# A change to a kernel

A Trainium2 kernel in Tile. Each change is traced through the code before it is run; then its result is given, and at the end why.

## The inputs

From the reference program:

~~~python
D_MODEL = 1024
BATCH = 1
SEQ = 1024
DEPTH = 2
DEC_BATCH = 8
DEC_SEQ = 8
PAST_LEN = 2048
PAGE_SIZE = 128
N_EVEN = (DEPTH + 1) // 2
N_ODD = DEPTH // 2
HEAD_DIM = 64
NORM_EPS = 1e-6
SC_DIM = D_MODEL // 2
SC_WIDTH = 3
RW_HEADS = (D_MODEL // 2) // HEAD_DIM
RW_DIM = RW_HEADS * HEAD_DIM
DECAY_LORA = 64
AAA_LORA = 64
GATE_LORA = 128
RW_SHIFT_W = 3 * RW_DIM + DECAY_LORA + AAA_LORA + GATE_LORA
RW_GN_EPS = 64e-5
IN0 = 3 * SC_DIM + RW_SHIFT_W
FOX_HEADS = (D_MODEL // 2) // HEAD_DIM
FOX_DIM = FOX_HEADS * HEAD_DIM
FOX_IN = 3 * FOX_DIM + FOX_HEADS
Q_BLOCK = 128
SSM_DIM = D_MODEL // 2
SSM_HEAD_DIM = 64
SSM_HEADS = SSM_DIM // SSM_HEAD_DIM
SSM_GROUPS = 2
SSM_STATE = 128
SSM_CONV = 4
SSM_CONV_DIM = SSM_DIM + 2 * SSM_GROUPS * SSM_STATE
SSD_CHUNK = 128
IN1 = FOX_IN + SSM_DIM + SSM_CONV_DIM + SSM_HEADS
FFN_HIDDEN = -(-8 * D_MODEL // (3 * 256)) * 256
kernel_name = 'hybrid_conv_rwkv7_fox_mamba2_step'
F32 = jnp.float32
~~~

The reference program's inputs, by name, type and shape:

~~~text
x_prompt: float32 [1, 1024, 1024]
x_sample: float32 [8, 8, 1024]
state_sc: float32 [1, 8, 2, 512]
state_shift: float32 [1, 8, 1792]
state_wkv: float32 [1, 8, 8, 64, 64]
cache_k: float32 [1, 160, 128, 8, 64]
cache_v: float32 [1, 160, 128, 8, 64]
cache_logf: float32 [1, 160, 128, 8]
state_ssm_conv: float32 [1, 8, 3, 1024]
state_ssm: float32 [1, 8, 8, 64, 128]
page_table: int32 [8, 16]
norm_mix: float32 [2, 1024]
norm_ffn: float32 [2, 1024]
norm_final: float32 [1024]
w_in0: float32 [1, 1024, 3328]
sc_conv_w: float32 [1, 3, 512]
rw_mu: float32 [1, 1792]
rw_w0: float32 [1, 512]
rw_w2: float32 [1, 64, 512]
rw_a0: float32 [1, 512]
rw_a2: float32 [1, 64, 512]
rw_g2: float32 [1, 128, 512]
rw_k_k: float32 [1, 512]
rw_k_a: float32 [1, 512]
rw_r_k: float32 [1, 8, 64]
rw_ln_w: float32 [1, 512]
rw_ln_b: float32 [1, 512]
w_out0: float32 [1, 1024, 1024]
w_in1: float32 [1, 1024, 3088]
fox_f_bias: float32 [1, 8]
ssm_conv_w: float32 [1, 4, 1024]
ssm_conv_b: float32 [1, 1024]
ssm_dt_bias: float32 [1, 8]
ssm_a_log: float32 [1, 8]
ssm_d: float32 [1, 8]
ssm_norm_w: float32 [1, 512]
w_out1: float32 [1, 1024, 1024]
w_gate: float32 [2, 1024, 2816]
w_up: float32 [2, 1024, 2816]
w_down: float32 [2, 2816, 1024]
~~~

## The kernel

This version passes the check below. Parts that the changes do not touch are left out, as marked.

~~~python
from contextlib import ExitStack, nullcontext
from itertools import chain, islice
import math
import numpy as np
import concourse.bass as bass
import concourse.tile as tile
from concourse import mybir
F32 = mybir.dt.float32
F32R = mybir.dt.float32r
I32 = mybir.dt.int32
AF = mybir.ActivationFunctionType
ALU = mybir.AluOpType
PSUM = bass.MemoryType.PSUM
DRAM = bass.MemoryType.DRAM
AX = mybir.AxisListType.X
P = 128
D = 1024
KT = 8
TP = 1024
NB = 8
LS = 8
NS = NB * LS
T = TP + NS
HP = 512
PAST = 2048
NPG = PAST // P
NF = 22
GH = 2
EPS = 1e-6
GN_EPS = 64e-5
CDEC = math.exp(-0.5)
NEG = -1e30
RATE = (5.5, 6, 1.8, 1.8, 1)
QY = 2
VY = 3
CF = (3, 6)
class Half:
    def __init__(self, i, smp, segs):
        self.i, self.segs = i, segs
# ... lines 40 to 45 stand in the diff
        return slice(self.g0, self.g0 + self.W)
    def pieces(self, lo, hi):
        for a, h, c in self.segs:
            b = a + (NS if len(self.segs) > 1 and a == 0 else self.W - a)
            p, q = max(a, lo), min(b, hi)
            if p < q:
                yield p, q, h, c + p - a, h * (NS + HP) + c + p - a
H0, H1 = Half(0, True, [(0, 0, 0)]), Half(1, False, [(0, 1, 0)])
F0, F1 = Half(1, False, [(0, 0, NS)]), Half(0, True, [(0, 0, 0), (NS, 1, 0)])
PP = {}
_n = 0
for _name, _w in (("nm0", 8), ("nf0", 8), ("nm1", 8), ("nf1", 8), ("nfin", 8), ("mu", 14), ("w0", 4), ("a0", 4),
                  ("kk", 4), ("ka", 4), ("rk", 4), ("lnw", 4), ("lnb", 4), ("scw", 12), ("cw", 32), ("cb", 8),
                  ("snw", 4), ("dd", 4), ("fdb", 1), ("alog", 1)):
    PP[_name] = _n
    _n += _w
NPP = _n
CC = {}
CN = []
for _pack, _items in enumerate(((("ident", 128), ("ones", 1), ("nhalf", 1)),
# ... lines 66 to 73 left out
    CN.append(_n)
def shape_constants():
# ... lines 76 to 84 left out
    put("ident", np.eye(P))
# ... lines 86 to 91 left out
    same = (s[:, None] // LS) == (t[None, :] // LS)
# ... lines 93 to 121 left out
class K:
    xp = None
    PS = {"acc": 4, "rk": 2, "ch": 2, "fs": 2}
    def col(self, name, i=0, rows=slice(0, P)):
        c = PP[name] + i
        return self.pp[rows, c:c + 1]
    def con(self, name, rows=slice(0, P)):
        pack, n, w = CC[name]
        return self.cc[pack][rows, n:n + w]
    def load_con(self, pool, pack):
        t = pool.tile([P, CN[pack]], F32, name="con%d" % pack)
        self.nc.sync.dma_start(t, self.A["cc%d" % pack])
        self.cc[pack] = t
    def bank(self, tag="rk"):
        pool = self.ps if tag == "acc" else self.mps
        return pool.tile([P, 512], F32, name=tag, tag=tag, bufs=self.PS[tag])
    def ft(self, H):
        return self.bp.tile([P, 576], F32, name="ft", tag="ft", bufs=4)[:, :H.W]
    def xt(self, H):
        pool = self.xp or self.bp
# ... lines 142 to 151 stand in the diff
    k.low.tensor_sub(wl, raw, wh)
    return wh, wl
def mm3(k, acc, wh, wl, xh, xl, first, last):
    mm = k.nc.tensor.matmul
    mm(acc, wh, xh, start=first, stop=False)
    mm(acc, wh, xl, start=False, stop=False)
    mm(acc, wl, xh, start=False, stop=last)
def gemm_tile(k, w, h, a, b, m=P):
    acc = k.bank("acc")
    for i in range(KT):
        mm3(k, acc[:m, :b - a], w[0][:, i * m:i * m + m], w[1][:, i * m:i * m + m], h[0][i][:, a:b], h[1][i][:, a:b], i == 0, i == KT - 1)
    return acc[:m, :b - a]
def split(k, hh, hl, v, eng=None):
    k.nc.scalar.copy(hh, v)
    (eng or k.nc.vector).tensor_sub(hl, v, hh)
def rsqrt(k, out, x):
    k.nc.gpsimd.tensor_tensor(out, x, k.con("nhalf").to_broadcast(list(x.shape)), op=ALU.pow)
def rms(k, H, xs, width, groups=None, ft=None, tag="acc"):
    nc = k.nc
    ft = ft or (lambda: k.ft(H))
    groups = groups or H.groups
    lo, hi = groups[0][0], groups[-1][1]
    blocks = [b for b in H.blocks if lo <= b[1] < hi]
    ss = ft()[:, lo:hi]
    for i, x in enumerate(xs):
        sq = ft()[:, lo:hi] if i else ss
# ... lines 178 to 184 stand in the diff
    for j, (l, _, _) in enumerate(blocks):
        nc.tensor.matmul(pt[:, j:j + 1], ss[:, l - lo:l - lo + P], k.con("ones"), start=True, stop=True)
# ... lines 187 to 214 stand in the diff
    def __init__(self, k, pool):
        nc, A = k.nc, k.A
        self.k, self.mp = k, pool
        self.st_sc = pool.tile([P, 4, 16], F32, name="st_sc")
        nc.sync.dma_start(self.st_sc, A["st_sc"])
        self.st_shift = pool.tile([P, 14, 8], F32, name="st_shift")
        nc.sync.dma_start(self.st_shift, A["st_shift"])
        self.o_sc = pool.tile([P, 4, 18], F32, name="o_sc")
# ... lines 223 to 228 stand in the diff
        for i, t in enumerate(self.lora):
            for c in range(2):
                nc.sync.dma_start(raw[64 * c:64 * c + 64], A["lora"][64 * (i if i < 2 else c):64 * (i if i < 2 else c) + 64])
            nc.scalar.copy(t, raw)
            if i == 2:
                nc.vector.tensor_sub(t, raw, t)
        self.g2 = pool.tile([P, 512], F32, name="g2")
# ... lines 236 to 246 stand in the diff
        self.state = []
        for p in range(4):
            s = pool.tile([P, 64], F32, name="S", tag="S%d" % p, bufs=2)
            nc.gpsimd.memset(s, 0.0)
            self.state.append(s)
    def dcol(self, o, i):
        return self.dv[:, o + i:o + i + 1]
    def tile(self, shape, name, bufs=1, tag=None):
        return self.mp.tile(shape, F32, name=name, tag=tag or name, bufs=bufs)
# ... lines 256 to 261 left out
    def short_conv(self, H, h):
        k = self.k
        nc = k.nc
        for i in range(4):
            wc = load_w(k, k.A["wi0"][4 + i])
            up = self.tile([P, 2 + HP], "up")
            us = self.tile([P, NB, 10], "us")
            gcs = k.ft(H)
            for a, b in H.groups:
                nc.scalar.copy(gcs[:, a:b], gemm_tile(k, wc, h, a, b))
            yield
            wh = load_w(k, k.A["wi0"][8 + i])
            nc.vector.tensor_copy(up[:, 0:2], self.o_sc[:, i, 0:2])
            if not H.i:
                nc.vector.tensor_copy(us[:, :, 0:2], by8(self.st_sc[:, i]))
            for a, b in H.groups:
                ph = gemm_tile(k, wh, h, a, b)
                s = H.off if a == 0 else 0
                if s:
                    nc.vector.tensor_mul(us[:, :, 2:], by8(gcs[:, 0:s]), by8(ph[:, 0:s]))
                nc.vector.tensor_mul(up[:, 2 + a + s - H.off:2 + b - H.off], gcs[:, a + s:b], ph[:, s:])
            yield
            nc.vector.tensor_copy(self.o_sc[:, i, 0:2], up[:, HP:HP + 2])
            cv = k.ft(H)
            taps = [(cv[:, H.off:], lambda j: up[:, j:j + HP])]
            if not H.i:
                nc.vector.tensor_copy(by8(self.o_sc[:, i, 2:]), us[:, :, 8:10])
                taps.append((by8(cv[:, 0:NS]), lambda j: us[:, :, j:j + LS]))
            for o, tap in taps:
                nc.vector.tensor_scalar(o, tap(0), k.col("scw", i), None, op0=ALU.mult)
                for j in (1, 2):
                    nc.vector.scalar_tensor_tensor(o, tap(j), k.col("scw", 4 * j + i), o, op0=ALU.mult, op1=ALU.add)
            wb = load_w(k, k.A["wi0"][i])
            for a, b in H.groups:
                pb = gemm_tile(k, wb, h, a, b)
# ... lines 297 to 312 stand in the diff
                nc.scalar.mul(ds, acc[:, :NS], om)
                a3, d3 = by8(acc[:, :NS]), by8(ds)
                mix(d3[:, :, 1:], a3[:, :, :7])
                mix(d3[:, :, 0:1], self.st_shift[:, i, :, None])
                V.tensor_copy(self.o_shift[:, i, 1:, None], a3[:, :, 7:8])
            c, n = a + s - H.off, b - a - s
            nc.scalar.mul(dp[:, c:c + n], acc[:, s:], om)
# ... lines 320 to 331 stand in the diff
                nc.scalar.activation(z, z, AF.Tanh, scale=0.5)
                nc.gpsimd.tensor_scalar(z, z, 1.0, None, op0=ALU.add)
            if i == 12:
                hl = [k.bp.tile([P, 576], F32R, name="zp", tag="ft", bufs=4)[:, :H.W] for _ in range(2)]
                split(k, hl[0], hl[1], z)
                for c in range(2):
                    for e in range(2):
                        r = 64 * (c ^ e)
                        nc.sync.dma_start(k.zl[H.i][c][r:r + 64], hl[e][64 * c:64 * c + 64].bitcast(F32))
            else:
                nc.sync.dma_start(k.zd[H.i][min(i, 12)], z)
            yield
    def recurrence(self, H):
        two = not H.i
        if two:
            kr = [self.k.bp.tile([P, 4, 128], F32, name="kr2", tag="x", bufs=8) for _ in range(2)]
            for h in range(2):
                self.k.nc.gpsimd.memset(kr[h][64 * (1 - h):64 * (2 - h)], 0.0)
            self.kr2 = kr
        us = [Unit(self, H, p, c0, two and p % 2) for c0 in (0, 256) for p in range(4)]
        if two:
            us.append(Unit(self, H, None, 0, 0))
        w = 2 if two else 1
        rounds = [us[i:i + w] for i in range(0, len(us), w)]
        yield from together([u.prepare() for u in rounds[0]])
        for i, r in enumerate(rounds):
            side = [u.finish() for u in rounds[i - 1]] if i else []
            if i + 1 < len(rounds):
                side += [u.prepare() for u in rounds[i + 1]]
            yield from together([u.core() for u in r], side)
        yield from together([u.finish() for u in rounds[-1]])
def together(main, side=()):
    main, side = list(main), list(side)
    while main or side:
        for g in list(main):
            if next(g, True):
                main.remove(g)
        while side:
            if next(side[0], True):
                side.pop(0)
# ... lines 372 to 377 left out
def drain(gen):
    while True:
        try:
            next(gen)
        except StopIteration as e:
            return e.value
def beside(gen, other, n=1):
    while True:
        try:
            next(gen)
        except StopIteration as e:
            return e.value
        for _ in range(n):
            next(other, None)
        yield
def weave(dense, side, rate, rest=True):
    due = 0.0
    for _ in dense:
        due += rate
        while due >= 1:
            due -= 1
            if next(side, True) and not rest:
                return
    if rest:
        drain(side)
def keep(gen, out):
    out.extend((yield from gen))
class Unit:
    def __init__(self, m, H, p, c0, alt):
        self.m, self.H, self.p, self.c0, self.alt = m, H, p, c0, alt
        self.smp = p is None
        self.cols = [(slice(64 * i, 64 * i + 64), i) for i in range(4)] if self.smp else [(slice(0, 256), p)]
        self.ts = slice(0, NS) if self.smp else slice(H.off + c0, H.off + c0 + 256)
        self.n = 64 if self.smp else 256
    def et(self, name, bufs=2):
# ... lines 413 to 417 left out
    def prepare(self):
        m, cols, n = self.m, self.cols, self.n
# ... lines 420 to 477 left out
        pb = k.bank()
# ... lines 479 to 482 left out
    def core(self):
        m, cols = self.m, self.cols
# ... lines 485 to 502 left out
                V.scalar_tensor_tensor(kr[h][hs, cs, 0:64], c3(self.xk)[hs, cs], k.col("kk", i, hs), c3(self.eE)[hs, cs], op0=ALU.mult, op1=ALU.mult)
# ... lines 504 to 507 left out
        for h in range(2):
            pb = k.bank()
# ... lines 510 to 516 left out
        def tt(name, bufs=1):
# ... lines 518 to 537 left out
        for j, lv in enumerate((2, 4) if self.smp else (2, 4, 8, 16)):
# ... lines 539 to 542 left out
            W = tt("wm")
            V.tensor_mul(W, c32(pw), b4("m%d" % lv))
            yield
            pu = k.bank()
# ... lines 547 to 554 left out
                    nc.tensor.transpose(pt[:, 128 * c:128 * c + 128], kb[:, c], k.con("ident"))
# ... lines 556 to 560 left out
                    nc.tensor.transpose(pt[:, 128 * c:128 * c + 128], self.xv[:, 128 * c:128 * c + 128], k.con("ident"))
# ... lines 562 to 569 left out
        if not self.smp:
            T0 = tt("t0")
            V.transpose(T0, T1)
            W = tt("wm")
# ... lines 574 to 580 left out
            pu = k.bank()
# ... lines 582 to 590 left out
    def chunks(self, kr, big, st, vu, T1):
# ... lines 592 to 596 left out
        pc = m.tile([P, 4], "pc", 2)
# ... lines 598 to 675 left out
    def finish(self):
        m, cols, n, oo = self.m, self.cols, self.n, self.oo
# ... lines 678 to 686 left out
        mm(pm[:, 0:256], k.con("blk"), oo, start=True, stop=True)
        V.scalar_tensor_tensor(oo, pm[:, 0:256], -1.0 / 64, oo, op0=ALU.mult, op1=ALU.add)
# ... lines 689 to 692 left out
        for j in range(2):
            mm(pv[:, 2 * j:2 * j + 2], s2[:, 128 * j:128 * j + 128], k.con("blk2"), start=True, stop=True)
        r = m.tile([P, 8], "gr", 2)
        V.tensor_scalar(r[:, 4:8], pv[:, 0:4], 1.0 / 64, GN_EPS, op0=ALU.mult, op1=ALU.add)
        rsqrt(k, r[:, 0:4], r[:, 4:8])
        V.tensor_copy(c3(s2), r[:, 0:4, None].to_broadcast([P, 4, 64]))
        yield
        pr = k.bank()
        for j in range(2):
            mm(pr[:, 128 * j:128 * j + 128], s2[:, 128 * j:128 * j + 128], k.con("ident"), start=True, stop=True)
        for sl, i in cols:
            V.scalar_tensor_tensor(oo[:, sl], oo[:, sl], k.col("lnw", i), pr[:, sl], op0=ALU.mult, op1=ALU.mult)
        yield
        for sl, i in cols:
            V.scalar_tensor_tensor(oo[:, sl], oo[:, sl], k.col("lnb", i), self.bv[:, sl], op0=ALU.add, op1=ALU.add)
        yield
        pg = k.bank()
        for sl, i in cols:
            mm(pg[:, sl], m.g2[:, 128 * i:128 * i + 128], sg[:, :n], start=True, stop=True)
        V.scalar_tensor_tensor(oo, oo, 0.5, pg[:, 0:256], op0=ALU.mult, op1=ALU.mult)
        for sl, i in cols:
            nc.sync.dma_start(k.ysp0[self.H.i][4 + i][:, self.ts], oo[:, sl])
def out_ffn(k, H, l, fill=iter(()), last=None):
    nc, A = k.nc, k.A
    y = k.parts(H)
    for i in range(KT):
        v = k.ft(H)
        for a, b, h, c, _ in H.pieces(0, H.W):
            nc.sync.dma_start(v[:, a:b], (k.ysp1 if l else k.ysp0)[h][i][:, c:c + b - a])
# ... lines 722 to 752 stand in the diff
            yield
        def down(ws, a, b):
            for q, w in ws:
                for j in range(4):
                    n = 4 * q + j
                    acc = k.bank("acc")
                    for i, (hh, hl) in enumerate(hid):
                        s = slice(512 * i + 128 * j, 512 * i + 128 * j + 128)
# ... lines 761 to 773 stand in the diff
                w = load_w(k, A["wd%d" % l][g, q])
                for a, b in H.groups:
                    drain(down([(q, w)], a, b))
                yield
    return xs
class Odd:
    def __init__(self, k, pool):
        nc, A = k.nc, k.A
        self.k, self.mp = k, pool
        self.st_conv = pool.tile([P, 8, 24], F32, name="st_conv")
        nc.sync.dma_start(self.st_conv, A["st_conv"])
        self.o_conv = pool.tile([P, 8, 27], F32, name="o_conv")
        nc.gpsimd.memset(self.o_conv, 0.0)
        k.load_con(pool, 2)
        self.dv = pool.tile([P, 40], F32, name="dv1")
        nc.vector.tensor_scalar(self.dv, k.pp[:, PP["cw"]:PP["cw"] + 40], 0.5, None, op0=ALU.mult)
        self.an = pool.tile([64, 1], F32, name="an")
        nc.scalar.activation(self.an[32:40], k.col("alog", 0, slice(32, 40)), AF.Exp)
        self.cc = pool.tile([8, 1], F32, name="ccar")
        nc.gpsimd.memset(self.cc, 0.0)
        self.ssc = pool.tile([P, 512], F32, name="ssc")
        nc.gpsimd.memset(self.ssc, 0.0)
        k.load_con(pool, 3)
        self.cl = pool.tile([8, NB, 1], F32, name="pcl")
# ... lines 798 to 815 stand in the diff
                    for i in range(2):
                        q.dma_start(parts[H.i][i][128 * p:128 * p + 128], hl[i].bitcast(F32))
                    if not H.i:
                        q.dma_start(smp[p], t[:, 0:NS])
                else:
                    q.dma_start(k.vd[H.i][p], t)
                if out:
                    q.dma_start(k.O[out][p][:, H.cols()], t)
                yield
        self.by_token(H, rw)
        for i in (4, 5, 6, 7, 0, 1, 2, 3):
            self.conv(H, h, i)
            yield
        for p in range(4):
            w = load_w(k, A["wi1"][12 + p])
            z = k.ft(H)
            for a, b in H.groups:
                acc = gemm_tile(k, w, h, a, b)
                nc.scalar.activation(z[:, a:b], acc, AF.Tanh, scale=0.5)
                nc.vector.scalar_tensor_tensor(z[:, a:b], z[:, a:b], 1.0, acc, op0=ALU.add, op1=ALU.mult)
            q.dma_start(k.sz[H.i][p], z)
            yield
    def latency(self, H):
        yield from self.attention(H)
        yield from self.ssd(H)
        if not H.i:
            yield from self.decode()
    def finish(self):
# ... lines 844 to 858 stand in the diff
        S.activation(e, e, AF.Exp, scale=-1.0)
        u = k.xt(H)[0:40]
        V.tensor_scalar(u, e, 2.0, None, op0=ALU.add)
        V.reciprocal(u, u)
        V.tensor_mul(u, u, e)
        V.tensor_mul(e, u, u)
        q = k.xt(H)[0:40]
        V.tensor_scalar(q, e, 1.0 / 17, None, op0=ALU.mult)
        for d in (15, 13, 11, 9, 7, 5, 3):
            V.scalar_tensor_tensor(q, q, 1.0 / d, e, op0=ALU.add, op1=ALU.mult)
        V.scalar_tensor_tensor(q, q, 1.0, u, op0=ALU.add, op1=ALU.mult)
        f8, s8 = slice(0, 8), slice(32, 40)
        lf = k.xt(H)[f8]
        V.tensor_scalar(lf, x[f8], 0.0, None, op0=ALU.min)
        V.scalar_tensor_tensor(lf, q[f8], -2.0, lf, op0=ALU.mult, op1=ALU.add)
        nc.scalar.dma_start(k.O["logf"][:, H.cols()], lf)
        rs = k.xt(H)[0:40]
        nc.scalar.dma_start(rs[f8], A["resets"][2:3, H.cols()].to_broadcast([8, W]))
        nc.scalar.dma_start(rs[s8], A["resets"][1:2, H.cols()].to_broadcast([8, W]))
        rw = k.xt(H)
        nc.gpsimd.memset(rw, 0.0)
        V.tensor_tensor_scan(rw[f8], rs[f8], lf, initial=0.0, op0=ALU.mult, op1=ALU.add)
        pr = slice(H.off, W)
        if not H.i:
            V.tensor_sub(rw[f8, pr], rw[f8, pr], rw[f8, NS - 1:NS].to_broadcast([8, HP]))
        else:
            V.tensor_scalar(rw[f8], rw[f8], self.cc, None, op0=ALU.add)
        V.tensor_copy(self.cc, rw[f8, W - 1:W])
        dt = k.xt(H)[s8]
        V.tensor_scalar(dt, x[s8], 0.0, None, op0=ALU.max)
        V.scalar_tensor_tensor(dt, q[s8], 2.0, dt, op0=ALU.mult, op1=ALU.add)
        da = e[s8]
        V.tensor_scalar(da, dt, self.an[s8], -1.0, op0=ALU.mult, op1=ALU.mult)
        ac = rw[s8]
        V.tensor_tensor_scan(ac, rs[s8], da, initial=0.0, op0=ALU.mult, op1=ALU.add)
        nc.scalar.dma_start(k.acd[H.i], ac)
        V.tensor_copy(rw[64:72], dt)
        for s, m in ((pr, 128), (slice(0, H.off), LS))[:2 - H.i]:
# ... lines 897 to 909 left out
        for dst, src, o in ((k.kc, lf[:, pr], 0), (k.qc, rw[f8, pr], 2)):
# ... lines 911 to 923 left out
            nc.tensor.transpose(pt[:, 128 * j:128 * j + 128], rw[:, H.off + 128 * j:H.off + 128 * j + 128], k.con("ident"))
# ... lines 925 to 927 left out
            nc.tensor.transpose(pt[:, 0:128], rw[:, 0:128], k.con("ident"))
            S.copy(tok[0:64, 4], pt[0:64, 0:128])
    def past(self):
        k = self.k
        nc, A = k.nc, k.A
        V = nc.vector
        with k.tc.tile_pool(name="fpast", bufs=1) as tp:
# ... lines 935 to 947 left out
            rs = tp.tile([P, 1024], F32, name="prs")
# ... lines 949 to 956 left out
            off = tp.tile([P, 8], F32, name="poff")
# ... lines 958 to 964 left out
    def attention(self, H):
        k = self.k
        nc, A = k.nc, k.A
# ... lines 968 to 971 left out
        with k.tc.tile_pool(name="fq", bufs=1) as qp:
            def tl(shape, name, bufs=1, tag=None):
                return qp.tile(shape, F32, name=name, tag=tag or name, bufs=bufs)
            for p in range(4):
                qa, qb, ka, kb_ = ([tl([r, w_], n, 1, "%s%d" % (n, x)) for x in range(2)]
# ... lines 977 to 994 left out
                        nc.tensor.transpose(pt[:, 128 * i:128 * i + 128], vT[:, 128 * i:128 * i + 128], k.con("ident"))
                    S.copy(vt[:, 4 * G.i:4 * G.i + 4], pt.rearrange("p (c s) -> p c s", s=128))
                yo = tl([P, HP], "yo")
                for i in range(4):
                    n = kb + 128 * i + 128
                    pTs = []
                    for x in range(2):
                        nm = tl([P, 8], "nm", 3)
                        pps = []
                        for j in range(0, n, 512):
                            w_ = min(512, n - j)
                            pp = k.bank("fs")[:, :w_]
# ... lines 1007 to 1026 left out
                                nc.tensor.transpose(pt[:, 128 * c:128 * c + 128], s[:, 128 * (j + c):128 * (j + c) + 128], k.con("ident"))
# ... lines 1028 to 1037 left out
    def decode(self):
        k = self.k
        nc, A = k.nc, k.A
        V, S = nc.vector, nc.scalar
        mm = nc.tensor.matmul
        with k.tc.tile_pool(name="fd", bufs=1) as dp:
            def tl(shape, name, bufs=1):
                return dp.tile(shape, F32, name=name, tag=name, bufs=bufs)
# ... lines 1046 to 1074 left out
            tiles = [(c, e) for c in range(2) for e in range(2)]
            loads = []
            yield
            for bp in range(4):
                s = tl([P, 17 * 128], "sd")
                for kc in range(NPG // 4):
                    nb = tl([P, 512], "ncdr", 2)
                    nc.sync.dma_start(nb, ncd[16 * bp:16 * bp + 16, None, 512 * kc:512 * kc + 512].to_broadcast([16, LS, 512]))
                    pg = dp.tile([1, 2, 4], I32, name="pg", tag="pg", bufs=2)
                    nc.sync.dma_start(pg, A["pt"][None, 2 * bp:2 * bp + 2, 4 * kc:4 * kc + 4])
                    ps = k.bank("fs")
                    for g in range(4):
                        kr = tl([P, 1024], "kv", 4)
                        for c in range(2):
                            with k.tc.issue_after(loads[-3].ins) if len(loads) > 2 else nullcontext():
                                r = nc.sync.value_load(pg[0:1, c, g:g + 1], min_val=0, max_val=npool - 1)
                            src = A["ck"][bass.ds(r, 1)]
# ... lines 1092 to 1123 left out
                for j in range(0, 17, 4):
                    m = min(4, 17 - j)
                    pt = k.bank()
                    for c in range(j, j + m):
                        t0 = 128 * (c // 2 * 2) + c % 2
                        src = s[:, t0:t0 + 255:2] if c < NPG else s[:, PAST:]
                        nc.tensor.transpose(pt[:, 128 * (c - j):128 * (c - j) + 128], src, k.con("ident"))
# ... lines 1131 to 1161 left out
    def conv(self, H, h, i):
# ... lines 1163 to 1171 left out
        for a, b in H.groups:
            acc = gemm_tile(k, w, h, a, b)
# ... lines 1174 to 1191 left out
    def ssd(self, H):
        k = self.k
        nc, A = k.nc, k.A
        V, G, S = nc.vector, nc.gpsimd, nc.scalar
        mm = nc.tensor.matmul
        ident = k.con("ident")
        W, off = H.W, H.off
        tok = self.tok[H.i]
        with k.tc.tile_pool(name="sd", bufs=1) as sp:
# ... lines 1201 to 1223 left out
            for p in range(4):
# ... lines 1225 to 1227 left out
                xt = tl([P, 5, 128], "xt", 2)
# ... lines 1229 to 1286 left out
                if off:
# ... lines 1288 to 1298 left out
                    V.scalar_tensor_tensor(y[:, 0:NS], y[:, 0:NS], k.col("dd", p), py[:, 0:NS], op0=ALU.mult, op1=ALU.add)
                    xw = tl([P, 4, 128], "xw", 1)[:, 0]
                    G.tensor_mul(h2(xw[0:64]), h2(xt[0:64, 4]), tok[0:64, 4, 96 + 2 * p:98 + 2 * p, None].to_broadcast([64, 2, 64]))
                    for q in range(2):
                        xx = tl([64, 4, 128], "xx")
                        G.tensor_mul(xx, xw[0:64, None, :].to_broadcast([64, 4, 128]),
                                     k.con("bsel1", slice(0, 64))[:, 4 * q:4 * q + 4, None].to_broadcast([64, 4, 128]))
# ... lines 1306 to 1308 left out
                        for x in range(2):
                            hs = slice(64 * x, 64 * x + 64)
                            G.tensor_mul(sn[:, :, hs], s0s[q][:, :, hs], dec[:, x, 4 + 4 * q:8 + 4 * q, None].to_broadcast([P, 4, 64]))
                        V.tensor_add(sn, sn, pt.rearrange("p (b d) -> p b d", b=4))
                        nc.sync.dma_start(k.O["ssm"][:, 4 * q:4 * q + 4, 128 * p:128 * p + 128], sn)
                z = tl([P, W], "lm", 2)
                nc.sync.dma_start(z, k.sz[H.i][p])
                V.scalar_tensor_tensor(y, y, 0.5, z, op0=ALU.mult, op1=ALU.mult)
                ys.append(y)
                yield
            rs = yield from rms(k, H, ys, 512, None, lambda: tl([P, W], "ac0", 2), "rk")
            for p in range(4):
                for a, b, r in rs:
                    V.scalar_tensor_tensor(ys[p][:, a:b], ys[p][:, a:b], k.col("snw", p), r, op0=ALU.mult, op1=ALU.mult)
                nc.sync.dma_start(k.ysp1[H.i][4 + p], ys[p])
def hybrid_step(tc, A, O):
    nc = tc.nc
    k = K()
    k.nc, k.tc, k.A, k.O, k.cc = nc, tc, A, O, {}
    k.low = nc.gpsimd
    with ExitStack() as es:
        cp = es.enter_context(tc.tile_pool(name="cp", bufs=1))
        dp = es.enter_context(tc.tile_pool(name="dp", bufs=1, space=DRAM))
        k.ps = es.enter_context(tc.tile_pool(name="ps", bufs=1, space=PSUM))
# ... lines 1333 to 1347 stand in the diff
                nc.sync.dma_start(k.xs[H.i][i], xs[i])
            return xs
        def final(H, xs, groups=None):
            rs = yield from rms(k, H, xs, D, groups)
            lo, hi = rs[0][0], rs[-1][1]
            for i in range(KT):
                for a, b, r in rs:
                    v = xs[i][:, a:b]
                    nc.vector.scalar_tensor_tensor(v, v, k.col("nfin", i), r, op0=ALU.mult, op1=ALU.mult)
                for a, b, _, _, g in H.pieces(lo, hi):
# ... lines 1358 to 1392 stand in the diff
            weave(third(), side, RATE[2], False)
            weave(ffn, side, RATE[3], False)
            k.low = nc.gpsimd
            drain(side)
            m.finish()
        with tc.tile_pool(name="x1", bufs=1) as k.xp:
            ffn1 = out_ffn(k, F1, 1, last=lambda xs, a, b: final(F1, xs, [(a, b)]))
            weave(ffn, islice(ffn1, 20), RATE[4])
            weave(ffn1, final(F0, x2), 1)
def scratch(k, dp):
    k.ysp0, k.ysp1, k.xs = ([[dp.tile([P, w], F32, name="%s%d%d" % (n, h, i)) for i in range(KT)] for h, w in enumerate((H0.W, H1.W))]
                            for n in ("ya", "yb", "xs"))
    k.acd = [dp.tile([8, w], F32, name="acd%d" % h) for h, w in enumerate((H0.W, H1.W))]
    k.ncn, k.cpd = (dp.tile([8, NS], F32, name=n) for n in ("ncn", "cpd"))
    k.qd, k.kd = ([dp.tile([P, NS], F32, name="%s%d" % (n, p)) for p in range(4)] for n in ("qd", "kd"))
    k.qp, k.kp = ([[dp.tile([512, HP], F32, name="%s%d%d" % (n, h, i)) for i in range(2)] for h in range(2)] for n in ("qp", "kp"))
    k.qc, k.kc = ([dp.tile([4, 8, HP], F32, name="%s%d" % (n, h)) for h in range(2)] for n in ("qc", "kc"))
    k.zd = [[dp.tile([P, w], F32, name="zd%d%d" % (h, i)) for i in range(13)] for h, w in enumerate((H0.W, H1.W))]
    k.zl = [[dp.tile([P, w], F32, name="zl%d%d" % (h, i)) for i in range(2)] for h, w in enumerate((H0.W, H1.W))]
    k.ncd = dp.tile([NB, 2, 4, PAST], F32, name="ncd")
    k.vd, k.sz, k.xcd = ([[dp.tile([P, w], F32, name="%s%d%d" % (n, h, i)) for i in range(8 if n == "xc" else 4)]
                                for h, w in enumerate((H0.W, H1.W))] for n in ("vd", "sz", "xc"))
def tiles_of(w):
    kk, n = w.shape
    return np.ascontiguousarray(w.reshape(kk // P, P, n // P, P).transpose(2, 1, 0, 3).reshape(n // P, P, kk))
def feat(v):
    return np.asarray(v).reshape(-1, P).T
def lay_out(i):
    a = {}
    xs = np.concatenate([i["x_sample"].reshape(NS, D), i["x_prompt"].reshape(TP, D)], 0)
    a["xT"] = np.ascontiguousarray(xs.T.reshape(KT, P, T))
    a["wi0"] = tiles_of(i["w_in0"][0])
# ... lines 1425 to 1427 left out
    for n, c in enumerate(shape_constants()):
        a["cc%d" % n] = c
    pp = np.zeros((P, NPP), np.float32)
# ... lines 1431 to 1437 left out
    for name, src in (("mu", "rw_mu"), ("w0", "rw_w0"), ("a0", "rw_a0"), ("kk", "rw_k_k"), ("ka", "rw_k_a"),
                      ("rk", "rw_r_k"), ("lnw", "rw_ln_w"), ("lnb", "rw_ln_b"), ("scw", "sc_conv_w"), ("cw", "ssm_conv_w"),
                      ("cb", "ssm_conv_b"), ("snw", "ssm_norm_w")):
# ... lines 1441 to 1448 left out
    w1 = i["w_in1"][0]
    a["wi1"] = tiles_of(np.concatenate([w1[:, 0:1536], w1[:, 1544:3080]], 1))
    wfd = np.zeros((D, 64), np.float32)
# ... lines 1452 to 1470 left out
def kernel(**inputs):
# ... lines 1472 to 1475 left out
    A = {n: nc.dram_tensor("in_" + n, a.shape, mybir.dt.from_np(a.dtype), kind="ExternalInput").ap() for n, a in arrays.items()}
# ... lines 1477 to 1501 left out
~~~

## The check

Each version is built for the chip and then run in the instruction-level simulator with its race detector on. The run must end, and the outputs must be finite and agree with the reference within bounds. A version can fail by a data race, a semaphore race, a deadlock, NaN or inf, wrong values, a read of memory that it has not written, or a refusal by the build. The simulator fills memory that was never written with NaN and refuses most reads of bytes that still belong to an earlier tile. Tile gives a tile its slot at its first write; tiles of one tag take their slots in the order in which the code first writes them, while other ready work may be reordered; a deadlock over slots is found when the kernel is built.

## Change 1, to the kernel above

~~~diff
--- before.py
+++ after.py
@@ -40,6 +40,7 @@
         self.off = NS if smp else 0
         self.W = self.off + HP
         self.groups = ((0, 320), (320, 576)) if smp else ((0, 512),)
+        self.two = self.groups if smp else ((0, 256), (256, 512))
         self.blocks = ([(0, 0, 64)] if smp else []) + [(self.off + 128 * j, self.off + 128 * j, 128) for j in range(4)]
         self.g0 = segs[0][1] * (NS + HP) + segs[0][2]
     def cols(self):
@@ -142,10 +143,13 @@
         return pool.tile([P, 576], F32, name="x", tag="x", bufs=8)[:, :H.W]
     def parts(self, H):
         return [[self.bp.tile([P, H.W], F32R, name=n, tag="%s%d" % (n, H.i), bufs=KT) for _ in range(KT)] for n in ("hh", "hl")]
-def load_w(k, src, n=D):
+def fetch(k, src, n=D):
+    raw = k.wp.tile([P, D], F32, name="wraw", tag="wraw", bufs=2)[:, :n]
+    k.nc.scalar.dma_start(raw, src)
+    return raw
+def load_w(k, src, n=D, raw=None):
     nc = k.nc
-    raw = k.wp.tile([P, D], F32, name="wraw", tag="wraw", bufs=2)[:, :n]
-    nc.scalar.dma_start(raw, src)
+    raw = fetch(k, src, n) if raw is None else raw
     wh = k.wp.tile([P, D], F32R, name="wh", tag="wh", bufs=2)[:, :n]
     nc.scalar.copy(wh, raw)
     wl = k.wp.tile([P, D], F32R, name="wl", tag="wl", bufs=2)[:, :n]
@@ -178,7 +182,7 @@
         nc.scalar.activation(sq, x[:, lo:hi], AF.Square)
         if i:
             nc.vector.tensor_add(ss, ss, sq)
-        if i % 2:
+        if i % 4 == 3:
             yield
     pt = k.bank(tag)
     nb = len(blocks)
@@ -187,28 +191,36 @@
     r = k.bp.tile([P, 16], F32, name="rs", tag="rs", bufs=2)
     nc.vector.tensor_scalar(r[:, 8:8 + nb], pt[:, :nb], 1.0 / width, EPS, op0=ALU.mult, op1=ALU.add)
     rsqrt(k, r[:, 0:nb], r[:, 8:8 + nb])
-    yield
     out = []
     for a, b in groups:
         pb = k.bank(tag)
         for j, (_, c, w) in enumerate(blocks):
             if a <= c < b:
-                nc.tensor.matmul(pb[:, c - a:c - a + w], r[:, j:j + 1].to_broadcast([P, P]), k.con("ident")[:, :w], start=True, stop=True)
+                nc.tensor.transpose(pb[:, c - a:c - a + P], r[:, j:j + 1].to_broadcast([P, P]), k.con("ident"))
         out.append((a, b, pb[:, :b - a]))
     yield
     return out
-def rms_split(k, H, xs, gname):
-    nc = k.nc
-    h = k.parts(H)
-    rs = yield from rms(k, H, xs, D)
-    for i in range(KT):
-        v = k.ft(H)
-        for a, b, r in rs:
-            nc.vector.scalar_tensor_tensor(v[:, a:b], xs[i][:, a:b], k.col(gname, i), r, op0=ALU.mult, op1=ALU.mult)
-        split(k, h[0][i], h[1][i], v, nc.gpsimd if i % 2 else nc.vector)
-        if i % 2:
-            yield
-    return h
+class Norm:
+    def __init__(self, k, H, xs, gname):
+        self.k, self.H, self.xs, self.gname = k, H, xs, gname
+        self.h = k.parts(H)
+    def group(self, a, b):
+        k, h = self.k, self.h
+        (_, _, r), = yield from rms(k, self.H, self.xs, D, [(a, b)])
+        for i in range(KT):
+            v = k.ft(self.H)[:, a:b]
+            k.nc.vector.scalar_tensor_tensor(v, self.xs[i][:, a:b], k.col(self.gname, i), r, op0=ALU.mult, op1=ALU.mult)
+            split(k, h[0][i][:, a:b], h[1][i][:, a:b], v, k.nc.gpsimd if i % 2 else k.nc.vector)
+            if i % 4 == 3:
+                yield
+    def pair(self, w0, w1, m0=P, m1=P):
+        k, h = self.k, self.h
+        (a, b), (c, d) = self.H.two
+        yield from self.group(a, b)
+        p0 = gemm_tile(k, w0, h, a, b, m0)
+        yield from self.group(c, d)
+        p1 = gemm_tile(k, w1, h, a, b, m1)
+        return [p0, gemm_tile(k, w0, h, c, d, m0)], [p1, gemm_tile(k, w1, h, c, d, m1)]
 def by8(ap):
     return ap.rearrange("p (b s) -> p b s", b=NB)
 class Even:
@@ -223,6 +235,14 @@
         nc.gpsimd.memset(self.o_sc, 0.0)
         self.o_shift = pool.tile([P, 14, 9], F32, name="o_shift")
         nc.gpsimd.memset(self.o_shift, 0.0)
+        self.dv = pool.tile([P, 30], F32, name="dv")
+        dv = self.dv
+        nc.vector.tensor_scalar(dv[:, 0:14], k.pp[:, PP["mu"]:PP["mu"] + 14], -1.0, 1.0, op0=ALU.mult, op1=ALU.add)
+        for o, n, f in ((14, "w0", 0.5), (18, "a0", 0.5), (22, "ka", 0.5), (26, "kk", -0.5)):
+            nc.vector.tensor_scalar(dv[:, o:o + 4], k.pp[:, PP[n]:PP[n] + 4], f, None, op0=ALU.mult)
+    def ready(self):
+        k, pool = self.k, self.mp
+        nc, A = k.nc, k.A
         k.load_con(pool, 1)
         self.lora = [pool.tile([P, 512], F32R, name="lora%d" % i) for i in range(3)]
         raw = self.tile([P, 512], "up")
@@ -236,11 +256,6 @@
         nc.sync.dma_start(self.g2, A["rw_g2"])
         self.reset = pool.tile([P, 512], F32, name="reset")
         nc.sync.dma_start(self.reset, A["resets"][0:1, 0:512].to_broadcast([P, 512]))
-        self.dv = pool.tile([P, 30], F32, name="dv")
-        dv = self.dv
-        nc.vector.tensor_scalar(dv[:, 0:14], k.pp[:, PP["mu"]:PP["mu"] + 14], -1.0, 1.0, op0=ALU.mult, op1=ALU.add)
-        for o, n, f in ((14, "w0", 0.5), (18, "a0", 0.5), (22, "ka", 0.5), (26, "kk", -0.5)):
-            nc.vector.tensor_scalar(dv[:, o:o + 4], k.pp[:, PP[n]:PP[n] + 4], f, None, op0=ALU.mult)
         self.krz = [pool.tile([P, 4, 128], F32, name="krz%d" % h) for h in range(2)]
         for h in range(2):
             nc.gpsimd.memset(self.krz[h][64 * (1 - h):64 * (2 - h)], 0.0)
@@ -297,16 +312,17 @@
                 nc.vector.tensor_mul(cv[:, a:b], cv[:, a:b], pb)
             nc.sync.dma_start(k.ysp0[H.i][i], cv)
             yield
-    def shift_mix(self, H, h, i, dp, ds):
+    def shift_mix(self, H, h, i, dp, ds, accs):
         k = self.k
         nc = k.nc
         V = nc.vector
-        w = load_w(k, k.A["wi0"][12 + i])
+        if accs is None:
+            w = load_w(k, k.A["wi0"][12 + i])
         mu, om = k.col("mu", i), self.dcol(0, i)
         def mix(o, prev):
             V.scalar_tensor_tensor(o, prev, mu, o, op0=ALU.mult, op1=ALU.add)
-        for a, b in H.groups:
-            acc = gemm_tile(k, w, h, a, b)
+        for j, (a, b) in enumerate(H.groups):
+            acc = accs[j] if accs else gemm_tile(k, w, h, a, b)
             s = 0
             if H.off and a == 0:
                 s = NS
@@ -320,12 +336,12 @@
             mix(dp[:, c + 1:c + n], acc[:, s:s + n - 1])
             mix(dp[:, c:c + 1], self.o_shift[:, i, 0:1])
             V.tensor_copy(self.o_shift[:, i, 0:1], acc[:, s + n - 1:s + n])
-    def project(self, H, h):
+    def project(self, H, h, first=None):
         k = self.k
         nc = k.nc
         for i in (12, 4, 0, 8, 5, 1, 9, 13, 6, 2, 10, 7, 3, 11):
             z = k.ft(H)
-            self.shift_mix(H, h, i, z[:, H.off:], z[:, 0:H.off])
+            self.shift_mix(H, h, i, z[:, H.off:], z[:, 0:H.off], first.pop(0) if first else None)
             if i == 12:
                 nc.scalar.activation(z[0:64], z[0:64], AF.Tanh)
             elif i == 13:
@@ -722,31 +738,38 @@
         split(k, y[0][i], y[1][i], v)
         if i % 4 == 3:
             yield
-    xs = []
-    for n in range(KT):
-        w = load_w(k, A["wo%d" % l][n])
-        x = k.xt(H)
-        for a, b, h, c, g in H.pieces(0, H.W):
-            nc.sync.dma_start(x[:, a:b], k.xs[h][n][:, c:c + b - a] if l else A["xT"][n][:, g:g + b - a])
-        for a, b in H.groups:
-            nc.vector.tensor_add(x[:, a:b], x[:, a:b], gemm_tile(k, w, y, a, b))
-        xs.append(x)
-        yield
-    h = yield from beside(rms_split(k, H, xs, "nf%d" % l), fill)
+    xs, ws = [], []
+    for n, js in [(n, (0, 1)) for n in range(KT - 2)] + [(n, (j,)) for j in range(2) for n in (KT - 2, KT - 1)]:
+        if not js[0]:
+            ws.append(load_w(k, A["wo%d" % l][n]))
+            x = k.xt(H)
+            for a, b, h, c, g in H.pieces(0, H.W):
+                nc.sync.dma_start(x[:, a:b], k.xs[h][n][:, c:c + b - a] if l else A["xT"][n][:, g:g + b - a])
+            xs.append(x)
+        for a, b in (H.two if len(js) > 1 else H.two[js[0]:js[0] + 1]):
+            nc.vector.tensor_add(xs[n][:, a:b], xs[n][:, a:b], gemm_tile(k, ws[n], y, a, b))
+        if len(js) > 1 or n == KT - 1:
+            yield
+    nr = Norm(k, H, xs, "nf%d" % l)
+    h = nr.h
+    first = yield from beside(nr.pair(load_w(k, A["wg%d" % l][0]), load_w(k, A["wu%d" % l][0])), fill)
     for g in range(NF // GH):
         hid = []
         for f in range(GH * g, GH * g + GH):
-            w = load_w(k, A["wg%d" % l][f])
-            pg = [gemm_tile(k, w, h, a, b) for a, b in H.groups]
+            gs = H.groups if f else H.two
+            if f:
+                w = load_w(k, A["wg%d" % l][f])
+            pg = [gemm_tile(k, w, h, a, b) for a, b in gs] if f else first[0]
             s = k.ft(H)
-            for (a, b), pc in zip(H.groups, pg):
+            for (a, b), pc in zip(gs, pg):
                 nc.scalar.activation(s[:, a:b], pc, AF.Tanh, scale=0.5)
                 nc.vector.scalar_tensor_tensor(s[:, a:b], s[:, a:b], 1.0, pc, op0=ALU.add, op1=ALU.mult)
             yield
-            w = load_w(k, A["wu%d" % l][f])
+            if f:
+                w = load_w(k, A["wu%d" % l][f])
             hh, hl = (k.bp.tile([P, 576], F32R, name=n, tag=n, bufs=GH + 1)[:, :H.W] for n in ("hidh", "hidl"))
-            for a, b in H.groups:
-                pu = gemm_tile(k, w, h, a, b)
+            for j, (a, b) in enumerate(gs):
+                pu = gemm_tile(k, w, h, a, b) if f else first[1][j]
                 nc.vector.scalar_tensor_tensor(s[:, a:b], s[:, a:b], 0.5, pu, op0=ALU.mult, op1=ALU.mult)
                 split(k, hh[:, a:b], hl[:, a:b], s[:, a:b])
             hid.append((hh, hl))
@@ -761,13 +784,17 @@
                         mm3(k, acc[:, :b - a], w[0][:, s], w[1][:, s], hh[:, a:b], hl[:, a:b], i == 0, i == GH - 1)
                     nc.vector.tensor_add(xs[n][:, a:b], xs[n][:, a:b], acc[:, :b - a])
                     yield
-        if last and g == NF // GH - 1:
+        if g == NF // GH - 1:
             ws = [(q, load_w(k, A["wd%d" % l][g, q])) for q in range(2)]
             done = iter(())
-            for a, b in H.groups if len(H.groups) > 1 else ((0, 256), (256, 512)):
-                yield from beside(down(ws, a, b), done)
-                drain(done)
-                done = last(xs, a, b)
+            for a, b in H.two:
+                if last:
+                    yield from beside(down(ws, a, b), done)
+                    drain(done)
+                    done = last(xs, a, b)
+                else:
+                    drain(down(ws, a, b))
+                    yield
             yield from done
         else:
             for q in range(2):
@@ -798,18 +825,21 @@
         self.vidx = pool.tile([P, NB * NPG // 2], I32, name="vidx")
         self.tok = [pool.tile([P, 5 - i, 128], F32, name="tok%d" % i) for i in range(2)]
         self.past()
-    def dense(self, H, h):
+    def dense(self, H, nr):
         k = self.k
         nc, A = k.nc, k.A
         q = nc.scalar if H.i else nc.sync
-        rw = self.gates(H, h)
+        first, accs = yield from nr.pair(load_w(k, A["wi1"][0]), load_w(k, A["wfd"], 512), P, 64)
+        h = nr.h
+        rw = self.gates(H, accs)
         yield
         for j, f, parts, smp, out in ((0, 0.125, k.qp, k.qd, None), (4, 1.0, k.kp, k.kd, "kT"), (8, 1.0, None, None, "vT")):
             for p in range(4):
-                w = load_w(k, A["wi1"][j + p])
+                if j + p:
+                    w = load_w(k, A["wi1"][j + p])
                 t = k.ft(H)
-                for a, b in H.groups:
-                    nc.scalar.mul(t[:, a:b], gemm_tile(k, w, h, a, b), f)
+                for x, (a, b) in enumerate(H.groups if j + p else H.two):
+                    nc.scalar.mul(t[:, a:b], gemm_tile(k, w, h, a, b) if j + p else first[x], f)
                 if parts:
                     hl = [k.bp.tile([P, 576], F32R, name=n, tag=n, bufs=GH + 1)[:, :HP] for n in ("hidh", "hidl")]
                     split(k, hl[0], hl[1], t[:, H.off:])
@@ -844,15 +874,13 @@
         k = self.k
         k.nc.sync.dma_start(k.O["conv"], self.o_conv)
         k.nc.sync.dma_start(k.O["ssm"][:, NB], self.ssc)
-    def gates(self, H, h):
+    def gates(self, H, accs):
         k = self.k
         nc, A = k.nc, k.A
         V, S = nc.vector, nc.scalar
         W = H.W
-        w = load_w(k, A["wfd"], 512)
         x = k.xt(H)[0:40]
-        for a, b in H.groups:
-            acc = gemm_tile(k, w, h, a, b, 64)
+        for (a, b), acc in zip(H.two, accs):
             V.tensor_scalar(x[:, a:b], acc[0:40], k.col("fdb", 0, slice(0, 40)), None, op0=ALU.add)
         e = k.xt(H)[0:40]
         S.activation(e, x, AF.Abs)
@@ -1333,15 +1361,16 @@
         k.wp = es.enter_context(tc.tile_pool(name="wp", bufs=1))
         k.bp = es.enter_context(tc.tile_pool(name="bp", bufs=1))
         scratch(k, dp)
-        def x_in(H):
-            xs = [k.xt(H) for _ in range(KT)]
-            for i in range(KT):
-                nc.sync.dma_start(xs[i], A["xT"][i][:, H.cols()])
-            return xs
-        x0 = x_in(H0)
         k.pp = cp.tile([P, NPP], F32, name="pp")
         nc.sync.dma_start(k.pp, A["pp"])
-        k.load_con(cp, 0)
+        raws = [fetch(k, A["wi0"][12 + i]) for i in (12, 4)]
+        x0 = [k.xt(H0) for _ in range(KT)]
+        for a, b in H0.two:
+            for i in range(KT):
+                nc.sync.dma_start(x0[i][:, a:b], A["xT"][i][:, H0.cols()][:, a:b])
+            if not a:
+                k.load_con(cp, 0)
+        ws = [load_w(k, None, raw=r) for r in raws]
         def ffn0(H, fill=iter(())):
             xs = yield from out_ffn(k, H, 0, fill)
             for i in range(KT):
@@ -1358,35 +1387,40 @@
                     nc.sync.dma_start(O["yT"][i][:, g:g + b - a], xs[i][:, a:b])
                 yield
         with tc.tile_pool(name="m0", bufs=1) as mp, tc.tile_pool(name="mps", bufs=1, space=PSUM) as k.mps:
-            norm = rms_split(k, H0, x0, "nm0")
-            next(norm)
+            nr = Norm(k, H0, x0, "nm0")
+            h0 = nr.h
+            tiles = [list(x) for x in drain(nr.pair(*ws))]
             m = Even(k, mp)
-            h0 = drain(norm)
             h1 = []
             def first():
                 yield from m.short_conv(H0, h0)
                 yield from m.project(H1, h1)
                 yield from islice(conv1, CF[0])
             def norm1():
-                h1.extend((yield from rms_split(k, H1, x_in(H1), "nm0")))
-            weave(m.project(H0, h0), norm1(), 1)
+                m.ready()
+                x1 = [k.xt(H1) for _ in range(KT)]
+                for i in range(KT):
+                    nc.sync.dma_start(x1[i], A["xT"][i][:, H1.cols()])
+                yield
+                nr = Norm(k, H1, x1, "nm0")
+                yield from nr.group(0, 512)
+                h1.extend(nr.h)
+            weave(m.project(H0, h0, tiles), norm1(), 1)
             x0 = []
             conv1 = m.short_conv(H1, h1)
             def second():
                 x0.extend((yield from ffn0(H0, islice(conv1, CF[1]))))
+                yield from conv1
             weave(first(), m.recurrence(H0), RATE[0])
             weave(second(), m.recurrence(H1), RATE[1])
-            h0 = drain(beside(rms_split(k, H0, x0, "nm1"), conv1))
-            drain(conv1)
             m.finish()
         with tc.tile_pool(name="m1", bufs=1) as mp, tc.tile_pool(name="mps1", bufs=1, space=PSUM) as k.mps:
             m = Odd(k, mp)
-            drain(m.dense(H0, h0))
+            drain(m.dense(H0, Norm(k, H0, x0, "nm1")))
             x2 = []
             def third():
                 x1 = yield from ffn0(H1)
-                h = yield from rms_split(k, H1, x1, "nm1")
-                yield from m.dense(H1, h)
+                yield from m.dense(H1, Norm(k, H1, x1, "nm1"))
             ffn = keep(out_ffn(k, F0, 1), x2)
             k.low = nc.vector
             side = chain(m.latency(H0), m.latency(H1))
~~~

### Trace

**Step 1. The hunks, in order.**
- `Half`: new `self.two`, (0,320),(320,576) for H0 and F1's counterpart with samples, (0,256),(256,512) otherwise.
- `fetch` split out of `load_w`. Tags `wraw`, `wh` and `wl` keep `bufs=2`.
- `rms`: fewer yields, and the broadcast is now `transpose` writing P columns of a PSUM bank.
- `rms_split` replaced by `Norm`: `group` normalises one column range, and `pair` interleaves two groups with four GEMM tiles of tag `acc` (4 banks).
- `Even`: `dv` moves up in `__init__`, and the other loads move into `ready`.
- `shift_mix`/`project`: take ready PSUM tiles for i = 12 and 4.
- `out_ffn`: reordered `wo` loop, then `beside(nr.pair(load_w(..), load_w(..)), fill)`; the last `wd` round is split by `H.two`.
- `dense`/`gates`: take `pair` results.
- `hybrid_step`: loads reordered, `norm1` calls `m.ready()`, `conv1` is drained in `second`.

**Step 2. The transpose broadcast.** `nc.tensor.transpose(pb[:, c - a:c - a + P], r[:, j:j + 1].to_broadcast([P, P]), k.con("ident"))` gives row-wise r[j]. Is the 64-wide sample block overrun? For H0 group (0,320) the blocks start at c = 0, 64, 192. The first writes columns 0..127, the second rewrites 64..191, and the third writes 192..319. Columns 64..127 end with the prompt block's values, since TensorE matmuls complete in program order. For (320,576) the starts are 320 and 448, giving 0..255. The last block ends exactly at the group edge, so the values stand.

**Step 3. Four `acc` banks in `pair`.** Order of first writes: pt, pb, p0, pt', pb', p1, p0', p1'. After pb' the live tiles are p0 and pb'. The pt tiles are released after `tensor_scalar`. p1 and p0' take free banks, and p1' takes the one freed by pb', whose readers are all traced inside the second `group`. Four results are then live in four banks. At startup, `tiles` is consumed by `project` at i = 12 and i = 4 before any further GEMM. `norm1`'s first trip between them runs `m.ready()` and x loads only and then yields, so no `acc` request intervenes. The startup use fits.

**Step 4. Startup data.** `ws = [load_w(k, None, raw=r) for r in raws]` reads two `wraw` tiles, which are exactly 2 slots. `k.pp` is written before `Even` computes `dv` from it. `con0` is loaded before `Norm` uses `ones`. `project` runs its first trip before `m.ready()`; i = 12 uses `mu`, `dv`, `st_shift` and `o_shift`, all written in `__init__`. This startup call is `drain(nr.pair(*ws))`, with nothing interleaved, so the two held weights disturb nobody.

**Step 5. Weights held across yields, with `fill`.** In `out_ffn`: `first = yield from beside(nr.pair(load_w(k, A["wg%d" % l][0]), load_w(k, A["wu%d" % l][0])), fill)`. Both `load_w` calls are evaluated first, so `wh` slot 0 holds wg[0] and slot 1 holds wu[0]; `wl` likewise. Their last readers are `gemm_tile(k, w0, h, c, d, m0)` and `gemm_tile(k, w1, h, c, d, m1)`, at the very end of `pair`.

Is `fill` empty here? `second` calls `ffn0(H0, islice(conv1, CF[1]))` with `CF = (3, 6)`. `conv1 = m.short_conv(H1, h1)` yields three times per i, 12 in all. `first` takes `CF[0]` = 3, which finishes i = 0, so six trips remain for `fill`.

**Step 6. The first trips by hand.** `beside` runs `next(gen)`: `group(0, 320)` enters `rms` and reaches the yield after square i = 3. Then `next(other, None)` resumes `conv1` at i = 1: `wc = load_w(k, k.A["wi0"][4 + i])`. Its `wh` is the third tile in a tag of 2 slots, so it needs the release of wg[0]. That release depends on all accessors of wg[0], which include p0 and p0', both traced later.

Could the scheduler run p0 and p0' ahead of conv's GEMMs? p0 and p0' are first writes of `acc` tiles. The same conv step runs `gemm_tile(k, wc, h, a, b)`, whose `acc` tile comes before p0's in code order: `rms` has not even reached its `pt`. Tiles of one tag are first written in code order, so p0 and p0' must follow conv's `acc`. Conv's `acc` needs `wc`, `wc` needs wg[0]'s slot, and that slot needs p0'. The cycle is closed:

wc's `wh` → release of wg[0] → p0' → conv's `acc` first write → wc's `wh`.

A middle trip (`wh = load_w(k, k.A["wi0"][8 + i])`) and the sixth trip have the same form while `pair` is unfinished. The old code had `beside(rms_split(...), fill)`, with no weight held during the fill, so this hold is new.

**Step 7. Does some line lift it?** `load_w` still says `tag="wh", bufs=2`, and `k.wp` is one pool for all. `short_conv` takes its weights only from `load_w`. Nothing closes the suspicion.

**Step 8. Other places of the same kind.** The split of n = 6, 7 in `out_ffn` holds two weights over one yield. For `ffn0` the partner is `recurrence`, whose printed lines call no `load_w`. In `weave(ffn, islice(ffn1, 20), RATE[4])`, ffn1 holds two weights over its yields while ffn loads others. That repeats the hazard if ffn is still running, but how far ffn has come depends on lines left out.

`dense` for H0 is drained alone. In `third`, its partner is `m.latency`, whose printed lines load nothing through `wp`. `gates` zips `H.two` with two [64]-row tiles and reads rows 0..39, which is in range.

**Step 9. Weighing.** Numerics, startup order and bank count hold in the printed lines. The slot cycle in the first `ffn0(H0, ...)` follows on every schedule from two `wh` slots, a nonempty `fill`, and the code order of `acc` first writes. The forecast is that the build will find a deadlock over slots.

Verdict before the run: it deadlocks (chance of passing: 4 in 100).

### Result

The version deadlocked.

~~~text
DeadlockException: Deadlock detected!
Tile up_8328 (needed by I-8452, InstTensorCopy from kernel.py::289) is waiting for a slot of tag 'up' (without tag= or offset=, a tile's tag is its name) of pool 'm0' (bufs=1); all of that tag's slots are held by up_7894.
Tile wh_7890 (needed by I-7891, InstTensorCopy from kernel.py::154) is waiting for a slot of tag 'wh' (without tag= or offset=, a tile's tag is its name) of pool 'wp' (bufs=2); all of that tag's slots are held by wh_7867, wh_7873.
Tile wraw_8143 (needed by I-8144, InstDMACopy from kernel.py::148) is waiting for a slot of tag 'wraw' (without tag= or offset=, a tile's tag is its name) of pool 'wp' (bufs=2); all of that tag's slots are held by wraw_7888, wraw_7982.
If the tiles on a line above must be live at the same time, raise bufs= for their tag or give some of them another tag.
  line 1512, in kernel: with tile.TileContext(nc) as tc:
~~~

## Trying a fix

Step 6 found it: `wh_7890` is the conv weight, waiting at line 154, and `wh_7867`, `wh_7873` are the held gate and up weights. The `up` and `wraw` waits likely follow. With `bufs=2`, two weights must not stay held across yields where the partner loads; step 8's places likely need the same.

~~~diff
--- before.py
+++ after.py
@@ -214,10 +214,11 @@
             if i % 4 == 3:
                 yield
-    def pair(self, w0, w1, m0=P, m1=P):
+    def pair(self, load, m0=P, m1=P):
         k, h = self.k, self.h
         (a, b), (c, d) = self.H.two
         yield from self.group(a, b)
-        p0 = gemm_tile(k, w0, h, a, b, m0)
+        p0 = gemm_tile(k, load(0), h, a, b, m0)
         yield from self.group(c, d)
+        w0, w1 = load(0), load(1)
         p1 = gemm_tile(k, w1, h, a, b, m1)
         return [p0, gemm_tile(k, w0, h, c, d, m0)], [p1, gemm_tile(k, w1, h, c, d, m1)]
@@ -749,9 +750,9 @@
         for a, b in (H.two if len(js) > 1 else H.two[js[0]:js[0] + 1]):
             nc.vector.tensor_add(xs[n][:, a:b], xs[n][:, a:b], gemm_tile(k, ws[n], y, a, b))
-        if len(js) > 1 or n == KT - 1:
+        if js[-1] and n != KT - 2:
             yield
     nr = Norm(k, H, xs, "nf%d" % l)
     h = nr.h
-    first = yield from beside(nr.pair(load_w(k, A["wg%d" % l][0]), load_w(k, A["wu%d" % l][0])), fill)
+    first = yield from beside(nr.pair(lambda i: load_w(k, A[("wg%d", "wu%d")[i] % l][0])), fill)
     for g in range(NF // GH):
         hid = []
@@ -795,5 +796,6 @@
                 else:
                     drain(down(ws, a, b))
-                    yield
+                    if a:
+                        yield
             yield from done
         else:
@@ -830,5 +832,6 @@
         nc, A = k.nc, k.A
         q = nc.scalar if H.i else nc.sync
-        first, accs = yield from nr.pair(load_w(k, A["wi1"][0]), load_w(k, A["wfd"], 512), P, 64)
+        held = [load_w(k, A["wi1"][0]), load_w(k, A["wfd"], 512)]
+        first, accs = yield from nr.pair(lambda i: held[i], P, 64)
         h = nr.h
         rw = self.gates(H, accs)
@@ -1390,5 +1393,5 @@
             nr = Norm(k, H0, x0, "nm0")
             h0 = nr.h
-            tiles = [list(x) for x in drain(nr.pair(*ws))]
+            tiles = [list(x) for x in drain(nr.pair(lambda i: ws[i]))]
             m = Even(k, mp)
             h1 = []
@@ -1432,5 +1435,5 @@
         with tc.tile_pool(name="x1", bufs=1) as k.xp:
             ffn1 = out_ffn(k, F1, 1, last=lambda xs, a, b: final(F1, xs, [(a, b)]))
-            weave(ffn, islice(ffn1, 20), RATE[4])
+            weave(ffn, islice(ffn1, 19), RATE[4])
             weave(ffn1, final(F0, x2), 1)
 def scratch(k, dp):
~~~

The FFN pair loads its gate weight for one product and loads it again after the second group, so no weight waits across a yield with `conv1` or the other FFN. The `wo` and last `wd` splits no longer yield while holding two; 19 trips end where 20 did. No buffer grows. The four `acc` results still fit. The remaining risk is `ft` or `acc` pressure in left-out lines, or a numeric fault the deadlock hid. Chance of passing: 80 in 100.

The patched version passed the check.

The run confirms that the slot cycle is gone and the outputs agree; the patched version was not run on a chip. It cures the fault and keeps `fill` beside `pair`. It gives up preloading both FFN weights, fetches `wg` twice and drops two yield points. "last `wd` splits no longer yield while holding two" is false: with `last`, `down(ws, a, b)` still does. That step 8's places "need the same" is unproven.

## Why change 1 failed

A slot returns only after the last access to its tile, and, as stated with the check, tiles of one tag are first written in code order. Together with `bufs=2` these decide the case. Before the change, `fill` ran beside `rms_split`, which loaded no weight, and the gate weight was loaded only after it. Each convolution trip therefore found slots whose readers all stood earlier in the code.

On a chip. The build stops while the instructions are being ordered, so no program exists and nothing reaches a chip.

The trace in hindsight. The trace's forecast was right. Steps 5 and 6 decided it, and the message confirms their slot count.

Step 1 has two false phrases. "F1's counterpart with samples": F1 is itself `Half(0, True, ...)`. "the other loads move into `ready`": `st_sc` and `st_shift` are still loaded in `__init__`.

Step 4's "all written in `__init__`" is false for `mu`: `k.col("mu", i)` reads `k.pp`, which `hybrid_step` loads before `Even` is built. The order is still safe.

The six trips of step 5 are the bound that `islice` sets; `conv1` itself has 12 - 3 = 9 left. `pair` yields 5 + 5 = 10 times, so all six fall inside it.

Step 8's "For `ffn0` the partner is `recurrence`" is false for H1: `ffn0(H1)` runs in `third`, beside `m.latency`.

Step 8 left the `ffn`/`ffn1` overlap open, resting on left-out lines. `ffn1`'s 20 trips were 2 + 8 + 10, reaching `pair`'s last yield. The patched version takes 2 + 7 + 10 = 19 and holds no weight over them, so its pass does not tell whether the old overlap would have deadlocked. The startup order of steps 3 and 4 passes in the patched version.

To carry over. When a change keeps tiles in use across a generator's yields, and another generator is stepped at those yields, count the held slots of each shared tag against `bufs`. Then check whether the releasing reader must follow what the other generator writes, through the order of first writes in any shared tag or through a dependence.
